# A change to a kernel

A Trainium2 kernel in raw Bass. Each change is traced through the code before it is run; then its result is given, and at the end why.

## The inputs

From the reference program:

~~~python
D_MODEL = 1024
BATCH = 1
SEQ = 512
DEPTH = 1
N_MOD = 6
EPS = 1e-6
GM_CHUNK = 128
GM_HEAD = 128
GM_GROUPS = D_MODEL // GM_HEAD
GM_WIDTH = GM_GROUPS * GM_HEAD
SSM_INNER = 2 * D_MODEL
SSM_HEAD_DIM = 64
SSM_HEADS = SSM_INNER // SSM_HEAD_DIM
SSM_GROUPS = 8
SSM_STATE = 128
SSM_CONV = 4
SSM_CHUNK = 128
CONV_DIM = SSM_INNER + 2 * SSM_GROUPS * SSM_STATE
D_FF = 4 * D_MODEL
IN_SIZES = (GM_WIDTH, GM_WIDTH, SSM_INNER, CONV_DIM, SSM_HEADS, D_MODEL, D_MODEL)
IN_WIDTH = sum(IN_SIZES)
CHUNK = 64
D_MIX = D_MODEL
D_POOL = D_MIX // 2
POOL_WINDOWS = (2, 4, 8, 16)
N_POOL_GROUPS = len(POOL_WINDOWS)
POOL_GROUP = D_POOL // N_POOL_GROUPS
D_RWKV = D_MIX - D_POOL
RWKV_HEAD = 64
N_RWKV_HEADS = D_RWKV // RWKV_HEAD
DECAY_LORA = 64
AAA_LORA = 64
D_SHIFT = 3 * D_RWKV + DECAY_LORA + AAA_LORA
D_IN = 2 * D_POOL + D_SHIFT + D_RWKV
NORM_EPS = 1e-6
GN_EPS = 64e-5
_drawn_inputs = setup_inputs
def setup_inputs(seed=0):
    out = dict(first_inputs(seed))
    for name, value in second_inputs(seed + 1).items():
        if name != "x":
            out[name + "_2"] = value
    return out
def setup_inputs(seed=0):
    import zlib
    import numpy as np
    out = dict(_drawn_inputs(seed))
    spreads = {}
    factors = {'b_mod': 2.683,
     'gm_norm_w': 8.0,
     'gm_bs': 3.859,
     'conv_b': 8.0,
     'd_skip': 5.315,
     'ssm_norm_w': 5.3,
     'pool_scale_2': 3.527,
     'a0_2': 3.133,
     'k_k_2': 6.323,
     'gn_gain_2': 3.035,
     'gn_bias_2': 7.32}
    for name, (base, spread) in spreads.items():
        noise = np.random.default_rng([zlib.crc32(name.encode()), seed]).standard_normal(out[name].shape)
        drawn = base * np.exp(spread * noise) if base else spread * noise
        out[name] = jnp.asarray(drawn.astype(out[name].dtype))
    for name, factor in factors.items():
        out[name] = (out[name] * factor).astype(out[name].dtype)
    return out
~~~

## The kernel

This version passes the check below. Parts that the changes do not touch are left out, as marked.

~~~python
from contextlib import ExitStack
import concourse.bass as bass
from concourse import mybir
F32 = mybir.dt.float32
F32R = mybir.dt.float32r
BF16 = mybir.dt.bfloat16
U8 = mybir.dt.uint8
ALU = mybir.AluOpType
ACTF = mybir.ActivationFunctionType
P = 128
EM05 = 0.6065306597126334
T = 512
NC = 4
D = 1024
KT = 8
# ... lines 16 to 25 left out
K7 = (0, 1, 2, 4, 5, 6, 3)
def build_program(nc, A, out, blocks):
# ... lines 28 to 37 left out
    XT = sb("XT", [P, KT, T])
    ident = sb("ident", [P, P])
    ones = sb("ones", [P, P])
# ... lines 41 to 51 left out
    small = sb("small", [P, 64])
    cact = sb("cact", [P, 8])
    raw = [sb(f"raw{i}", [P, KT, 128]) for i in range(3)]
    whi = [sb(f"whi{i}", [P, KT, 128], F32R) for i in range(3)]
    wlo = [sb(f"wlo{i}", [P, KT, 128], F32R) for i in range(3)]
    Hh = sb("Hh", [P, KT, T], F32R)
    Hl = sb("Hl", [P, KT, T], F32R)
    tmp = [sb(f"tmp{i}", [P, T]) for i in range(3)]
    acc = sb("acc", [P, T])
    rb = sb("rb", [P, T])
    EPS, GEPS, warm = small[:, 0:1], small[:, 1:2], small[:, 60:61]
# ... lines 63 to 112 left out
    OT, = region(0, ("OT", [P, NC, D]))
    PS = ctx.enter_context(nc.psum_tensor("PS", [P, 8, T], F32))
    BK = [PS[:, i, :] for i in range(8)]
# ... lines 116 to 129 left out
    for name, ap, n in (("pool_scale_2", vec("pool_scale_2"), 4), ("shift_mu_2", vec("shift_mu_2"), 13),
                        ("w0_2", vec("w0_2"), 4), ("a0_2", vec("a0_2"), 4), ("k_k_2", vec("k_k_2"), 4),
                        ("k_a_2", vec("k_a_2"), 4),
                        ("r_k_2", A["r_k_2"].rearrange("a (n q) d -> (a n) (q d)", q=2), 4),
# ... lines 134 to 144 left out
    def cols(w, c0, n=128, k0=0, kt=KT):
        return w[k0 * 128:(k0 + kt) * 128, c0:c0 + n].rearrange("(k p) n -> p k n", p=P)
    W_IN, W_MOD, W2 = A["w_in"][0], A["w_mod"][0], A["w_in_2"][0]
    tiles, tile0 = [], {}
    def weight(name, *aps):
        tile0[name] = len(tiles)
        tiles.extend(aps)
    weight(("dt", 0), cols(W_IN, OFF["dt"]))
    for g in range(8):
        for j, c0 in enumerate((OFF["x"] + g * 256, OFF["x"] + g * 256 + 128, OFF["b"] + g * 128, OFF["c"] + g * 128)):
            weight(("cv", 4 * g + j), cols(W_IN, c0))
        for j in range(2):
            weight(("z", 2 * g + j), cols(W_IN, OFF["z"] + g * 256 + j * 128))
    for kind in ("v", "u", "ga", "gb"):
        for m in range(8):
            weight((kind, m), cols(W_IN, OFF[kind] + m * 128))
    for m in range(8):
        weight(("ba", m), cols(A["w_branch_gm"][0], m * 128))
    for m in range(8):
        weight(("b2", m), cols(A["w_branch_ssm"][0], m * 128, k0=8))
    for m in range(8):
        weight(("b1", m), cols(A["w_branch_ssm"][0], m * 128))
    for m in range(8):
        weight(("wo", m), cols(A["w_out"][0], m * 128))
    for f in range(2):
        for m in range(16):
            weight(("f1", 16 * f + m), cols(A["w_ff1"][0], (16 * f + m) * 128))
        for m in range(8):
            weight(("f2", 8 * f + m), cols(A["w_ff2"][0], m * 128, k0=16 * f), cols(A["w_ff2"][0], m * 128, k0=16 * f + 8))
    weight(("lr", 0), cols(W2, OFF2["lr"]))
    for n, m in ORDER2:
# ... lines 176 to 184 stand in the diff
    N_PAR2 = 16 * 11
    N_BC, N_WS, N_W2 = N_PAR2 + 64, N_PAR2 + 80, N_PAR2 + 128
    s_const, s_par, s_par2 = sem("s_const"), sem("s_par"), sem("s_par2")
    s_x = [sem(f"s_xl{c}") for c in range(NC)]
    s_wm = [sem(f"s_wm{i}") for i in range(8)]
    s_raw = [sem(f"s_raw{i}") for i in range(3)]
    s_mraw = s_wm[4:6]
    s_whi, s_wlo, s_tile = sem("s_whi"), sem("s_wlo"), sem("s_tile")
    s_dve, s_act, s_pool = sem("s_dve_own"), sem("s_act_own"), sem("s_pool_own")
    s_pt, s_pc = sem("s_par_turned"), sem("s_par_cols")
    s_rx, s_xt0, s_xrs, s_xsp = sem("s_row_x"), sem("s_xt0"), sem("s_x_rstd"), sem("s_x_spread")
# ... lines 196 to 209 left out
    s_xt, s_sq, s_acc, s_sums, s_sqrt, s_rstd = (sem(n) for n in ("s_xt", "s_sq", "s_acc", "s_sums", "s_sqrt", "s_rstd"))
# ... lines 211 to 214 left out
    s_m2, s_xr, s_x2 = sem("s_masks"), sem("s_x_row"), sem("s_x2")
# ... lines 216 to 222 left out
    s_q, s_qa, s_qd, s_p, s_pv, s_pe = (sem(n) for n in ("s_q", "s_q_act", "s_q_dve", "s_p", "s_p_act", "s_p_dve"))
    s_s, s_sc, s_sb, s_y, s_yc = (sem(n) for n in ("s_s", "s_sc", "s_sb", "s_y", "s_yc"))
    s_gm, s_gmd, s_gs, s_gn = (sem(n) for n in ("s_gm", "s_gmd", "s_gs", "s_gn"))
    s_gt, s_pu, s_pg, s_pm, s_py = (sem(n) for n in ("s_gt", "s_pool_u", "s_pool_g", "s_pool_m", "s_pool_y"))
    s_xo, s_xg, s_o8 = sem("s_xo"), sem("s_xg"), sem("s_o8")
    s_ott, s_ot, s_od, s_out = sem("s_out_turned"), sem("s_ot_act"), sem("s_ot_dve"), sem("s_out")
    ring, freed_by = {}, [(s_xt0, 8)] * 3
    def turn(name, sm, value, bank=None):
        b = len(ring) % 3 if bank is None else bank
        ring[name] = (BK[b], *freed_by[b])
        freed_by[b] = (sm, value)
# ... lines 234 to 257 left out
    for q in range(29, 32):
        turn(("mod", q), s_mcol, q + 1)
    for i, kind in enumerate(("b2", "b1")):
        for m in range(8):
            turn((kind, m), s_mb, 8 * i + m + 1)
    for m in range(8):
        turn(("wo", m), s_xt, m + 1)
    turn(("sums", 0), s_sqrt, 1)
    turn(("spread", 0), s_nb, 8)
    for f in range(2):
        for m in range(16):
            turn(("f1", 16 * f + m), s_relu, 16 * f + m + 1)
        for m in range(8):
            turn(("f2", 8 * f + m), s_xt, 8 + 8 * f + m + 1)
    turn(("sums", 1), s_sqrt, 2, 1)
    turn(("sums", 2), s_rstd, 3, 2)
    turn(("spread", 1), s_nb, 16, 1)
    turn(("spread", 2), s_xr, 1, 2)
# ... lines 276 to 281 left out
    def turn2(name, sm, value):
        nonlocal nt2
        turn(name, sm, value, nt2 % 2)
        nt2 += 1
    turn2(("lr", 0), s_pad, 1)
    for f, window in enumerate(WINDOWS):
        turn(("dw", f), s_sgm, 2 * f + 1, 2)
        turn(("da", f), s_sgm, 2 * f + 2, 2)
        if f > 1:
            turn(("pm", f - 2), s_py, f - 1, 2)
        turn(("hk", f), s_ks, f + 1, 2)
        turn(("hv", f), s_bo, f + 1, 2)
        for n, m in window:
            name = (n + "2", m)
            if n == "ga":
                turn2(name, s_pg, m + 1)
            elif n == "gb":
                turn2(name, s_gt, m + 1)
            else:
                turn2(name, s_pad, padn[name])
    turn(("pm", 2), s_py, 3, 2)
# ... lines 303 to 313 stand in the diff
        pads[("r2", f)] = (1, (s_pu, f - 1) if f > 1 else (s_shift, shiftn[("r2", 0)]) if f else (s_shift, 1))
        pads[("v2", f)] = (0, (s_shift, shiftn[("k2", f)]))
        pads[("ua2", f)] = (2, (s_pu, f) if f else (s_m2, 16 + 3))
    def pad_of(name):
        return Z[f"pad{pads[name][0]}"]
    def pad_free(name):
        return pads[name][1]
    c3 = lambda ap: ap.rearrange("p (c t) -> p c t", c=NC)
    c8 = lambda ap: ap.rearrange("p (c t) -> p c t", c=8)
    two = lambda ap: ap.rearrange("p (a b t) -> p a b t", a=2, b=4)
    pair = lambda b: PS[:, b:b + 2, 0:256].rearrange("p a (b t) -> p a b t", b=4)
    h4 = lambda ap: ap.rearrange("p (h d) -> p h d", h=4)
    DT, AA, CU, NCU, EC, WE, EL, SC = (dts[:, i, :] for i in range(8))
# ... lines 327 to 333 left out
    def sp_program(sp):
        def load(t):
            if t >= 3:
                sp.wait_ge(s_wlo, t - 2)
            kt = tiles[t].shape[1]
            sp.dma_start(raw[t % 3][:, 0:kt, :], tiles[t]).then_inc(s_raw[t % 3], 16)
        def load_mod(q):
            if q < 2:
                sp.wait_ge(s_yb, 16)
            else:
                sp.wait_ge(s_mac, q - 1)
            sp.dma_start(mbuf[q % 2][:, :, :], cols(W_MOD, (16 + q) * 128)).then_inc(s_mraw[q % 2], 16)
        def load_x(c):
            sp.dma_start(xnat[:, c, :], A["x"][0, c * 128:(c + 1) * 128, :]).then_inc(s_x[c], 16)
        def load_mod0(j):
            for i in (4 + j, j):
                sp.dma_start(wm[i][:, :, :], cols(W_MOD, i * 256, 256)).then_inc(s_wm[i], 16)
        load_x(0)
        load_x(1)
        for to, ap in fill1:
            sp.dma_start(to, ap).then_inc(s_par, 16)
# ... lines 355 to 361 left out
        for to, ap in fill2:
            sp.dma_start(to, ap).then_inc(s_par2, 16)
# ... lines 364 to 367 left out
        sp.wait_ge(s_pc, 5)
        for i, name in enumerate(("dt_bias", "a_log", "d_skip")):
            sp.dma_start(bc[:, i, :], A[name].to_broadcast([P, 32])).then_inc(s_par2, 16)
        sp.dma_start(bsb[:, :, :], A["gm_bs"].rearrange("a g i -> a (g i)").to_broadcast([P, D])
                     .rearrange("p (g i) -> p g i", g=KT)).then_inc(s_par2, 16)
        mod_after = {tile0[name] + 2: q for q, name in enumerate(MODS)}
        for t in range(6, NT):
            load(t)
            if t == tile0[("u", 0)] + 2:
                sp.wait_ge(s_yb, 16)
                sp.dma_start(wraw[:, :, :], A["gm_ws"][0].rearrange("g i j -> i g j")).then_inc(s_par2, 16)
            if t in mod_after:
                load_mod(mod_after[t])
            if t == tile0[("lr", 0)] + 2:
                sp.wait_ge(s_relu, 1)
                sp.dma_start(Z["WU"][0:64, :], A["w_up_2"][0]).then_inc(s_par2, 16)
                sp.dma_start(Z["WU"][64:128, :], A["a_up_2"][0]).then_inc(s_par2, 16)
# ... lines 385 to 394 stand in the diff
    N_MSK = N_BD + 6 * 6 + 3 * 3
    def pool_program(pool):
        pool.memset(ident[:, :], 0.0).then_inc(s_const, 1)
        pool.wait_ge(s_const, 1)
        pool.affine_select(out=ident[:, :], in_=ident[:, :], compare_op=ALU.not_equal, fill=1.0, base=0,
                           pattern=[[-1, P]], channel_multiplier=1).then_inc(s_const, 1)
        pool.memset(ones[:, :], 1.0).then_inc(s_const, 1)
        pool.wait_ge(s_const, 3)
        pool.affine_select(out=triu[:, :], in_=ones[:, :], compare_op=ALU.is_ge, fill=0.0, base=0,
                           pattern=[[1, P]], channel_multiplier=-1).then_inc(s_const, 1)
        pool.tensor_copy(identb[:, :], ident[:, :]).then_inc(s_const, 1)
# ... lines 406 to 414 left out
        for i in range(2):
            pool.tensor_tensor(selc[:, i:i + 1], ident[:, 64 * i:64 * i + 1], ident[:, 64 * i + 32:64 * i + 33],
                               ALU.add).then_inc(s_const, 1)
        pool.wait_ge(s_const, 12)
        pool.tensor_tensor(selc[:, 0:1], selc[:, 0:1], selc[:, 1:2], ALU.add).then_inc(s_const, 1)
        own = 0
        pool.wait_ge(s_cact, 1)
        for q in range(32):
# ... lines 423 to 427 left out
            for n in (4, 2):
                pool.wait_ge(s_pool, own)
                pool.tensor_tensor(w[:, 0:n, :], w[:, 0:n, :], w[:, n:2 * n, :], ALU.add).then_inc(s_pool, 1)
# ... lines 431 to 434 left out
            pool.tensor_tensor(mac[q % 4][:, :], w[:, 0, :], w[:, 1, :], ALU.add).then_inc(s_mac, 1)
# ... lines 436 to 495 left out
    def pe_program(pe):
# ... lines 497 to 503 left out
        def gemm(name, xh, xl, base=None, at=(), order=None):
            bank, fs, fv = ring[name]
            pe.wait_ge(fs, fv)
            first, end = tile0[name], last_tile(name)
            for t in range(first, end):
                s = t % 3
                kt = tiles[t].shape[1]
                pe.wait_ge(s_whi, t + 1)
                pe.wait_ge(s_wlo, t + 1)
                for k in (order or range(kt)):
                    kk = (t - first) * KT + k
                    at_k = order.index(k) if order else kk
                    if base is not None:
                        pe.wait_ge(s_hi, base + at_k + 1)
                        pe.wait_ge(s_lo, base + at_k + 1)
                    pe.matmul(bank[:, :], whi[s][:, k, :], xh[:, kk, :], start=kk == 0, stop=False)
                    pe.matmul(bank[:, :], whi[s][:, k, :], xl[:, kk, :], start=False, stop=False)
                    last = pe.matmul(bank[:, :], wlo[s][:, k, :], xh[:, kk, :], start=False,
                                     stop=t == end - 1 and k == (order or range(kt))[-1])
                    if k == (order or range(kt))[-1]:
                        last.then_inc(s_tile, 1)
                    if k in at:
                        step()
            return bank
# ... lines 528 to 568 left out
        def part(t, *ks):
            bank = ring[(("dt", 0), ("cv", 0), ("cv", 1))[t]][0]
            pe.wait_ge(s_whi, t + 1)
            pe.wait_ge(s_wlo, t + 1)
            for k in ks:
# ... lines 574 to 577 left out
                last = pe.matmul(bank[:, :], wlo[t][:, k, :], Hh[:, k, :], start=False, stop=k == KT - 1)
            if k == KT - 1:
                last.then_inc(s_tile, 1)
# ... lines 581 to 706 left out
        def mod_total(q):
            bank, fs, fv = ring[("mod", q)]
# ... lines 709 to 720 left out
        def v_turn(m):
            bank, fs, fv = ring[("vt", m)]
# ... lines 723 to 783 left out
        def sums(n, src, sq, ac):
            bank, fs, fv = ring[("sums", n)]
            pe.wait_ge(fs, fv)
            pe.wait_ge(s_sq, sq)
            pe.wait_ge(s_acc, ac)
            for c in range(NC):
                ms = pe.matmul(bank[:, c:c + 1], src[:, c * 128:(c + 1) * 128], ones[:, 0:1], start=True, stop=True)
            ms.then_inc(s_sums, 1)
        def spread(n, src):
            bank, fs, fv = ring[("spread", n)]
            pe.wait_ge(fs, fv)
            pe.wait_ge(s_diag, n + 1)
            pe.matmul(bank[:, :], ones[:, :], src[:, :], start=True, stop=True).then_inc(s_spread, 1)
# ... lines 797 to 808 left out
        def low_rank(f, q, name):
            bank, fs, fv = ring[(name, f)]
            pe.wait_ge(fs, fv)
            pe.matmul(bank[:, :], Z["WU"][q:q + 64, f * 128:(f + 1) * 128], Z["LR"][q:q + 64, :],
                      start=True, stop=True).then_inc(s_dw, 1)
        def head_sums(name, src):
            bank, fs, fv = ring[name]
            pe.wait_ge(fs, fv)
            pe.matmul(bank[:, :], bd[:, :], src[:, :], start=True, stop=True).then_inc(s_hs, 1)
        def pooled(m):
            bank, fs, fv = ring[("pm", m)]
            pe.wait_ge(fs, fv)
# ... lines 821 to 846 left out
        def rwkv(f):
# ... lines 848 to 867 left out
            pe.wait_ge(s_pe, 2 * f)
# ... lines 869 to 954 left out
            for c in range(1, 7):
                if c == 1:
                    pe.wait_ge(s_pv, f + 1)
                    pe.wait_ge(s_pe, 2 * f + 1)
# ... lines 959 to 967 left out
                if c == 2:
                    for j in range(4):
                        for par, h in QUADS:
                            pe.matmul(BK[5 + par][HALF[h], j * 64:(j + 1) * 64], nat(Vn, par, h, j), mat(RK, par, h, j),
                                      start=j == 0, stop=False, skip_group_check=True)
                if c == 3:
                    for j in range(4):
                        for par, h in QUADS:
                            pe.matmul(BK[5 + par][HALF[h], j * 64:(j + 1) * 64], QG[HALF[par], h, j, 1, :],
                                      mat(RB, par, h, j), start=False, stop=False, skip_group_check=True)
                yield
            pe.wait_ge(s_sb, 2 * f + 2)
            pe.wait_ge(s_pe, 2 * f + 2)
            for c in range(1, 8):
                j, par = divmod(c, 2)
                ms = pe.matmul(BK[5 + par][:, j * 64:(j + 1) * 64], Sb[:, c, :], Rp[:, c, :], start=False, stop=c >= 6,
                               skip_group_check=True)
# ... lines 985 to 992 left out
            yield
            yield
        gemm(("lr", 0), Hh, Hl, B_H3)
        for f in range(4):
            main[0] = prep(f)
            for n, m in WINDOWS[f]:
                gemm((n + "2", m), Hh, Hl, None, ALL)
            drain()
            side[0] = rwkv(f)
        step()
        pooled(3)
# ... lines 1004 to 1039 stand in the diff
        def step(n=1):
            for _ in range(n):
                next(side[0], DONE)
                next(main[0], DONE)
        def drain():
            for _ in side[0]:
                pass
        def hi(t):
            if t >= NT:
                return
            s = t % 3
            kt = tiles[t].shape[1]
            act.wait_ge(s_raw[s], 16 * (t // 3 + 1))
            if t >= 3:
                act.wait_ge(s_tile, t - 2)
            act.activation(whi[s][:, 0:kt, :], raw[s][:, 0:kt, :], ACTF.Copy).then_inc(s_whi, 1)
        def slot(name):
            for t in range(tile0[name], last_tile(name)):
                hi(t + 2)
        def bank_of(name):
            act.wait_ge(s_tile, last_tile(name))
            return ring[name][0]
        def x_square(c):
            act.wait_ge(s_x[c], 16)
            act.activation(xs[:, c, :], xnat[:, c, :], ACTF.Square, accum_out=small[:, 4 + c:5 + c]).then_inc(s_rx, 1)
# ... lines 1065 to 1071 left out
        act.activation(small[:, 4:8], small[:, 4:8], ACTF.Sqrt, bias=EPS, scale=1.0 / D).then_inc(s_rx, 1)
        def mod_row(n):
# ... lines 1074 to 1076 left out
            act.activation(mrow[n % 2][:, :], BK[3 + n % 3][:, 0:256], ACTF.Copy).then_inc(s_mrow, 1)
        def h_hi(m):
            act.wait_ge(s_hb, m + 1)
            act.wait_ge(s_modc, 2 * (m // 2) + 2)
            act.activation(Hh[:, m, :], tmp[m % 3][:, :], ACTF.Identity, bias=modc[:, m:m + 1]).then_inc(s_hi, 1)
# ... lines 1082 to 1092 left out
        def dt_steps():
            for s in range(48):
                if s == 0:
                    act.wait_ge(s_tile, 1)
                    act.wait_ge(s_lo, 8)
                    act.activation(tmp[0][0:32, :], ring[("dt", 0)][0][0:32, :], ACTF.Copy).then_inc(s_dta, 1)
# ... lines 1099 to 1101 left out
                if s == 4:
# ... lines 1103 to 1105 left out
                    act.activation(DT, DT, ACTF.Exp, scale=-1.0).then_inc(s_dta, 1)
# ... lines 1107 to 1109 left out
                if s == 18:
                    act.wait_ge(s_dtt, 2)
                    act.activation(EL, BK[7][:, 128:256], ACTF.Exp).then_inc(s_dta, 1)
                    act.activation(cumb[0:96, :], BK[6][0:96, :], ACTF.Copy).then_inc(s_dta, 1)
                if s == 19:
                    act.activation(et[0:96, :], BK[6][0:96, :], ACTF.Exp).then_inc(s_dta, 1)
                    act.wait_ge(s_dta, 8)
                    act.activation(expb[0:96, :], et[0:96, :], ACTF.Copy).then_inc(s_dta, 1)
# ... lines 1118 to 1120 left out
                if s == 24:
                    act.wait_ge(s_dtv, 8)
                    act.activation(cumb[32:64, :], er[32:64, :], ACTF.Copy).then_inc(s_dta, 1)
                    act.activation(midb[64:96, :], er[64:96, :], ACTF.Copy).then_inc(s_dta, 1)
                if s == 28:
                    act.wait_ge(s_dtv, 11)
                    act.activation(cumb[64:96, :], er[64:96, :], ACTF.Copy).then_inc(s_dta, 1)
                if s == 30:
                    act.wait_ge(s_dtv, 9)
                    act.activation(expb[32:64, :], et[32:64, :], ACTF.Copy).then_inc(s_dta, 1)
                    act.activation(midb[64:96, :], et[64:96, :], ACTF.Copy).then_inc(s_dta, 1)
                if s == 34:
                    act.wait_ge(s_dtv, 12)
                    act.activation(expb[64:96, :], et[64:96, :], ACTF.Copy).then_inc(s_dta, 1)
                yield
        def conv(q):
# ... lines 1137 to 1139 left out
            for k in range(KT):
                if k == 0:
# ... lines 1142 to 1144 left out
                    act.activation(xr[q % 2][:, 3:T + 3], bank[:, :], ACTF.Copy).then_inc(s_cx, 1)
                if k == 1:
# ... lines 1147 to 1150 left out
                    act.activation(a[:, :], bank[:, :], ACTF.Identity, scale=cw(3, tile),
                                   bias=col("conv_b", tile)).then_inc(s_ca, 1)
# ... lines 1153 to 1158 left out
        def gate_z(i):
            g, j = divmod(i, 2)
            for k in range(KT):
                if k == 0:
# ... lines 1163 to 1165 left out
                    act.activation(CF[g % 2][4 + j][:, :], bank[:, :], ACTF.Tanh, scale=0.5).then_inc(s_ct, 1)
                yield
        def ssd(g):
            def decays(c, i):
# ... lines 1170 to 1176 left out
                for h in (2 * i, 2 * i + 1):
                    cc = c * 32 + g * 4 + h
                    e = act.activation(dec[n % 2][:, h * 128:(h + 1) * 128], BK[3][:, h * 128:(h + 1) * 128], ACTF.Exp,
                                       bias=NCU[:, cc:cc + 1])
                if i == 1:
                    e.then_inc(s_dec, 1)
            def natural(c):
# ... lines 1184 to 1187 left out
                act.activation(xn[n % 2][:, :], BK[4][:, :], ACTF.Copy).then_inc(s_xn, 1)
# ... lines 1189 to 1197 left out
        def tile_steps(name, n):
            for k in range(n):
                step()
                if k == 2:
                    slot(name)
# ... lines 1203 to 1220 left out
        def v_copy(m):
            act.wait_ge(s_vt, m + 1)
            act.activation(V[:, :, m * 128:(m + 1) * 128], c3(ring[("vt", m)][0][:, :]), ACTF.Copy).then_inc(s_v, 1)
        for m in range(KT):
# ... lines 1225 to 1232 left out
            act.activation(tmp[m % 3][:, :], bank[:, :], ACTF.Gelu_apprx_tanh).then_inc(s_vg, 1)
# ... lines 1234 to 1237 left out
        for c in range(NC):
# ... lines 1239 to 1243 left out
            act.activation(wraw[:, :, :].rearrange("p g i -> p (g i)"), V[:, c, :], ACTF.Square,
                           accum_out=small[:, 16 + c:17 + c]).then_inc(s_vsq, 1)
        act.wait_ge(s_vsq, 4)
        act.activation(small[:, 16:20], small[:, 16:20], ACTF.Sqrt, bias=EPS, scale=1.0 / D).then_inc(s_vsq, 1)
        def y_root(b):
            act.wait_ge(s_ysum, b + 1)
            act.activation(nrm[b][:, :], BK[5 + b][:, :], ACTF.Sqrt, bias=EPS, scale=1.0 / 1024).then_inc(s_yrt, 1)
        for m in range(KT):
# ... lines 1252 to 1258 left out
            act.activation(tmp[m % 2][:, :], bank[:, :], ACTF.Gelu_apprx_tanh).then_inc(s_ug, 1)
            for i in (2 * m, 2 * m + 1):
                if i >= 8:
                    act.wait_ge(s_ysum, 1)
                act.activation(sqb[i % 8][:, :], YB[:, i, :], ACTF.Square).then_inc(s_ysq, 1)
# ... lines 1264 to 1287 left out
        for m in range(KT):
            act.activation(Hh[:, m, :], YB[:, m, :], ACTF.Copy).then_inc(s_hi, 1)
        for m in range(KT):
            slot(("b2", m))
        for m in range(KT):
            slot(("b1", m))
            act.wait_ge(s_mm, m + 1)
            if m == 0:
                act.wait_ge(s_tile, last_tile(("b2", 7)))
            act.activation(R2h[:, m, :], GA[:, m, :], ACTF.Copy).then_inc(s_hi, 1)
        def square(m, xt, ac):
            act.wait_ge(s_xt, xt)
            if m == 0:
                act.activation(acc[:, :], XT[:, 0, :], ACTF.Square).then_inc(s_sq, 1)
            else:
                if m >= 4:
                    act.wait_ge(s_acc, ac + m - 3)
                act.activation(tmp[m % 3][:, :], XT[:, m, :], ACTF.Square).then_inc(s_sq, 1)
# ... lines 1306 to 1309 left out
        act.activation(warm, EPS, ACTF.Sqrt).then_inc(s_act, 1)
        act.wait_ge(s_sums, 1)
        act.activation(small[:, 24:28], ring[("sums", 0)][0][:, 0:4], ACTF.Sqrt, bias=EPS,
                       scale=1.0 / D).then_inc(s_sqrt, 1)
        for m in range(KT):
            act.wait_ge(s_nb, m + 1)
            if m == 0:
                act.wait_ge(s_tile, last_tile(("b1", 7)))
            act.activation(Hh[:, m, :], tmp[m % 3][:, :], ACTF.Identity, bias=modc[:, 24 + m:25 + m]).then_inc(s_hi, 1)
        for f in range(2):
            for m in range(16):
# ... lines 1321 to 1330 left out
                if f == 1 and m == 0:
                    act.wait_ge(s_tile, last_tile(("f2", 7)))
                act.activation(YBh[:, m, :], q[:, :], ACTF.Copy).then_inc(s_hi, 1)
            for m in range(KT):
                slot(("f2", 8 * f + m))
                if f == 1:
                    act.wait_ge(s_xt, 16 + m + 1)
                    for i, to in enumerate((acc, rb)):
                        scale = 1.0 if i == 0 else col("final_norm_w", m)
                        if m == 0:
                            b = to
                        else:
                            n = 2 * (m - 1) + i
                            b = tmp[n % 3]
                            act.wait_ge(s_acc, 7 + max(n - 2, 0)) if n >= 3 else act.wait_ge(s_lo, B_FF + 32)
                        act.activation(b[:, :], XT[:, m, :], ACTF.Square, scale=scale).then_inc(s_sq, 1)
        act.activation(warm, EPS, ACTF.Sqrt).then_inc(s_act, 1)
        act.wait_ge(s_sums, 2)
        act.activation(small[:, 24:28], ring[("sums", 1)][0][:, 0:4], ACTF.Sqrt, bias=EPS,
                       scale=1.0 / D).then_inc(s_sqrt, 1)
        act.wait_ge(s_x2, 1)
        act.activation(small[:, 28:32], small[:, 28:32], ACTF.Sqrt, bias=EPS, scale=1.0 / D).then_inc(s_sqrt, 1)
        for m in range(KT):
            act.wait_ge(s_nb, 8 + m + 1)
            if m == 0:
                act.wait_ge(s_tile, last_tile(("f2", 15)))
            act.activation(Hh[:, m, :], tmp[m % 3][:, :], ACTF.Copy).then_inc(s_hi, 1)
        act.wait_ge(s_spread, 3)
        act.activation(Z["YT"][:, :], ring[("spread", 2)][0][:, :], ACTF.Copy).then_inc(s_xr, 1)
        def pad_in(name):
            bank = bank_of(name)
            act.wait_ge(*pad_free(name))
            act.activation(pad_of(name)[:, 16:], bank[:, :], ACTF.Copy).then_inc(s_pad, 1)
        def gate_a(m):
            bank = bank_of(("ga2", m))
            act.wait_ge(s_py, m)
            act.activation(tmp[2][:, :], bank[:, :], ACTF.Silu).then_inc(s_pg, 1)
        def gate_b(m):
            bank = bank_of(("gb2", m))
            act.wait_ge(s_gn, m)
            act.activation(Z["GT"][:, :], bank[:, :], ACTF.Silu).then_inc(s_gt, 1)
        L = EM05
        def low_rank(f, i):
# ... lines 1374 to 1376 left out
            act.activation((WSG, WA)[i][:, :], ring[(("dw", "da")[i], f)][0][:, :], ACTF.Sigmoid,
                           bias=col(("w0_2", "a0_2")[i], f)).then_inc(s_sgm, 1)
        def prep(f):
            fx = Z[f"fx{f % 2}"]
            late = 4 if f == 0 else 0
            for s in range(8 * len(WINDOWS[f])):
# ... lines 1383 to 1393 left out
                if s == late + 4:
                    act.wait_ge(s_cs, 3 * f + 1)
                    act.activation(fx[:, 8:16], fx[:, 0:8], ACTF.Exp, scale=-L).then_inc(s_dx, 1)
                    act.wait_ge(s_cs, 3 * f + 2)
                    act.activation(fx[:, 16:24], c8(WCS[:, :])[:, :, 63], ACTF.Exp, scale=-L).then_inc(s_dx, 1)
                if s == late + 5:
                    act.activation(WIP[:, :], WCS[:, :], ACTF.Exp, scale=L).then_inc(s_dx, 1)
                if s == late + 6:
                    act.wait_ge(s_cs, 3 * f + 3)
                    act.wait_ge(s_dx, 5 * f + 3)
                    act.activation(WCS[:, :], WCS[:, :], ACTF.Exp, scale=-L).then_inc(s_dx, 1)
                    act.activation(WSG[:, :], WSG[:, :], ACTF.Exp, scale=-L).then_inc(s_dx, 1)
                if s == 8:
                    pad_in(("k2", f))
                if s == 12:
                    act.wait_ge(s_kk, f + 1)
                    act.wait_ge(s_keys, f)
                    act.activation(tmp[1][:, :], WKK[:, :], ACTF.Square).then_inc(s_kq, 1)
# ... lines 1412 to 1422 left out
        def natural(f, i, dst):
# ... lines 1424 to 1426 left out
            act.activation(dst, BK[7][:, :], ACTF.Copy).then_inc(s_nat, 1)
        def rwkv(f):
            KA, QG, Pb, Sb, CS = (Z[n] for n in ("KA", "QG", "Pb", "Sb", "CS"))
            act.wait_ge(s_q, f)
            act.activation(c8(Z["Xx"][:, :]), Z["id64"][:, :].unsqueeze(1).to_broadcast([P, 8, 64]),
                           ACTF.Copy).then_inc(s_id, 1)
# ... lines 1433 to 1438 left out
            act.activation(KA[0:64, :, :, 1, :], BK[5][0:64, :].rearrange("p (j h v) -> p j h v", j=4, h=2),
                           ACTF.Copy).then_inc(s_avc, 1)
            act.wait_ge(s_nt, 4 * f + 2)
            act.activation(KA[:, :, :, 0, :], BK[7][:, :].rearrange("p (j h k) -> p j h k", j=4, h=2),
                           ACTF.Copy).then_inc(s_nat, 1)
            yield
            for q in range(1, 6):
                n = 5 * f + q
                act.wait_ge(s_lw, 2 * n - 1)
                if q == 1:
                    act.wait_ge(s_gn, f)
                act.activation(Z["Ww"][:, :].rearrange("p (a t) -> p a t", a=2), PS[:, 3:5, 0:256],
                               ACTF.Copy).then_inc(s_ww, 1)
                act.wait_ge(s_lw, 2 * n)
                act.activation(Z["Tt"][:, :].rearrange("p (a t) -> p a t", a=2), PS[:, 5:7, 0:256],
                               ACTF.Copy).then_inc(s_ww, 1)
# ... lines 1455 to 1460 left out
            act.activation(QG[0:64, :, :, :, :].rearrange("p h j a t -> p h (j a t)"), PS[0:64, 3:5, :],
                           ACTF.Copy).then_inc(s_qa, 1)
# ... lines 1463 to 1465 left out
            for h in range(2):
                hs = slice(64 * h, 64 * h + 64)
                e = act.activation(Pb[hs, :, hs].rearrange("p (j a) t -> p a j t", a=2), pair(3)[hs, :, :, :], ACTF.Copy)
# ... lines 1469 to 1471 left out
            for c in range(1, 7):
                if c == 4:
                    act.wait_ge(s_sc, 6 * f + 3)
                    for h in range(2):
                        hs = slice(64 * h, 64 * h + 64)
                        e = act.activation(Sb[hs, 1:5, hs], CS[hs, 1:5, :], ACTF.Copy)
# ... lines 1478 to 1480 left out
            for h in range(2):
                hs = slice(64 * h, 64 * h + 64)
                e = act.activation(Sb[hs, 5:8, hs], CS[hs, 5:8, :], ACTF.Copy)
            e.then_inc(s_sb, 1)
            act.wait_ge(s_y, f + 1)
            act.wait_ge(s_gn, f)
            act.activation(Z["YT"][:, :].rearrange("p (j a t) -> p a j t", j=4, a=2), pair(5), ACTF.Copy).then_inc(s_yc, 1)
            yield
            act.wait_ge(s_gmd, f + 1)
            act.activation(Z["Ww"][:, :], Z["YT"][:, :], ACTF.Square).then_inc(s_gs, 1)
            yield
            act.wait_ge(s_gm, 2 * f + 2)
            act.activation(Z["Ww"][:, :], BK[7][:, :], ACTF.Sqrt, bias=GEPS, scale=1.0 / 64).then_inc(s_gs, 1)
            yield
            yield
        slot(("lr", 0))
        for f in range(4):
            main[0] = prep(f)
            for n, m in WINDOWS[f]:
                tile_steps((n + "2", m), KT)
            drain()
            side[0] = rwkv(f)
        gate_a(3)
        step()
        def y_hi(m):
            act.wait_ge(s_py, m + 1) if m < 4 else act.wait_ge(s_gn, m - 3)
            act.activation(Hh[:, m, :], Y[:, m, :], ACTF.Copy).then_inc(s_hi, 1)
        act.wait_ge(s_tile, last_tile(("ga2", 3)))
        for m in K7:
            y_hi(m)
        for m in range(6):
# ... lines 1512 to 1536 stand in the diff
        def own(ins):
            nonlocal nown
            ins.then_inc(s_dve, 1)
            nown += 1
        def step(n=1):
            for _ in range(n):
                next(side[0], DONE)
                next(main[0], DONE)
        def drain():
            for _ in side[0]:
                pass
        def lo(t):
# ... lines 1549 to 1552 left out
            v.wait_ge(s_whi, t + 1)
            if t >= 3:
                v.wait_ge(s_tile, t - 2)
            v.tensor_tensor(wlo[s][:, 0:kt, :], raw[s][:, 0:kt, :], whi[s][:, 0:kt, :].bitcast(F32),
                            ALU.subtract).then_inc(s_wlo, 1)
        def slot(name):
            for t in range(tile0[name], last_tile(name)):
                lo(t + 2)
        def bank_of(name):
            v.wait_ge(s_tile, last_tile(name))
            return ring[name][0]
        def split_lo(dst, src, hi):
            return v.tensor_tensor(dst, src, hi.bitcast(F32), ALU.subtract)
        def cols_of(ps, dst, n, scale):
            v.tensor_scalar(dst[:, 0:n], ps, scale, None, ALU.mult).then_inc(s_pc, 1)
        v.memset(small[:, 0:1], 1e-6).then_inc(s_pc, 1)
        v.memset(small[:, 1:2], 64e-5).then_inc(s_pc, 1)
        v.wait_ge(s_pt, 1)
        cols_of(BK[7][:, 384:512], pcB, 128, 1.0)
        def x_copy(m):
            v.wait_ge(s_xtt, m + 1)
            v.tensor_copy(XT[:, m, :], BK[m][:, :]).then_inc(s_xt0, 1)
# ... lines 1575 to 1577 left out
        v.reciprocal(small[:, 4:8], small[:, 4:8]).then_inc(s_xrs, 1)
        for m in (3, 4, 5, 6):
            x_copy(m)
        def h_cols(j):
            v.wait_ge(s_ms, 2 * j + 2)
            v.scalar_tensor_tensor(out=opc[:, 2 * j:2 * j + 2], in0=BK[6][:, 4 * j:4 * j + 2], scalar=1.0,
                                   in1=colr("b_mod", 8 + 2 * j, 2), op0=ALU.add, op1=ALU.add).then_inc(s_modc, 1)
            v.tensor_tensor(modc[:, 2 * j:2 * j + 2], BK[6][:, 4 * j + 2:4 * j + 4], colr("b_mod", 2 * j, 2),
                            ALU.add).then_inc(s_modc, 1)
# ... lines 1587 to 1595 left out
        def h_lo(m):
            v.wait_ge(s_hi, m + 1)
            v.wait_ge(s_modc, 2 * (m // 2) + 2)
            v.scalar_tensor_tensor(out=Hl[:, m, :], in0=tmp[m % 3][:, :], scalar=modc[:, m:m + 1],
                                   in1=Hh[:, m, :].bitcast(F32), op0=ALU.add, op1=ALU.subtract).then_inc(s_lo, 1)
# ... lines 1601 to 1622 left out
        def dt_steps():
            for s in range(48):
                if s == 2:
                    v.wait_ge(s_dtt, 1)
                    v.wait_ge(s_par2, N_BC)
                    v.tensor_tensor(c4(SC), c4(dtT[:, 0:128]), bcast(0), ALU.add).then_inc(s_dtv, 1)
# ... lines 1629 to 1631 left out
                if s == 6:
                    v.wait_ge(s_dta, 4)
                    v.tensor_scalar(CU, DT, 1.0, None, ALU.add).then_inc(s_dtv, 1)
# ... lines 1635 to 1646 left out
                if s == 11:
# ... lines 1648 to 1652 left out
                    v.scalar_tensor_tensor(out=DT, in0=SC, scalar=0.0, in1=AA, op0=ALU.max, op1=ALU.add).then_inc(s_dtv, 1)
# ... lines 1654 to 1659 left out
                if s == 20:
# ... lines 1661 to 1663 left out
                    v.tensor_tensor(WE, BK[7][:, 128:256], NCU, ALU.add).then_inc(s_dtv, 1)
# ... lines 1665 to 1716 left out
        def mod_total(q):
            v.wait_ge(s_mtot, q + 1)
            v.tensor_tensor(modc[:, 16 + q:17 + q], ring[("mod", q)][0][:, 0:1], colr("b_mod", 16 + q, 1),
                            ALU.add).then_inc(s_mcol, 1)
        def ssd(g):
# ... lines 1722 to 1746 left out
            def state_next(c):
# ... lines 1748 to 1753 left out
                else:
# ... lines 1755 to 1757 left out
                    v.tensor_tensor(to[:, :], to[:, :], BK[5][:, 0:256], ALU.add).then_inc(s_st, 1)
# ... lines 1759 to 1788 left out
        def tile_steps(name, n, at=4):
            for k in range(n):
                step()
                if k == at:
                    slot(name)
# ... lines 1794 to 1894 left out
        def add_square(to, b, sq, ac):
            v.wait_ge(s_sq, sq)
            if ac > 1:
                v.wait_ge(s_acc, ac - 1)
            v.tensor_tensor(to[:, :], to[:, :], b[:, :], ALU.add).then_inc(s_acc, 1)
# ... lines 1900 to 1959 left out
        v.tensor_tensor(sc4(1), ring[("sums", 2)][0][:, 0:4], sc4(0), ALU.mult).then_inc(s_rstd, 1)
# ... lines 1961 to 1973 left out
        def x_scaled(m):
            v.wait_ge(s_xr, 1)
            v.scalar_tensor_tensor(out=XT[:, m, :], in0=XT[:, m, :], scalar=col("final_norm_w", m), in1=Z["YT"][:, :],
                                   op0=ALU.mult, op1=ALU.mult).then_inc(s_x2, 1)
        own(v.tensor_scalar(Z["omka"][:, :], colr("k_a_2", 0, 4), -1.0, 1.0, ALU.mult, ALU.add))
        v.wait_ge(s_m2, N_C0)
        def shift(name, tile, dst):
# ... lines 1981 to 1986 left out
            v.scalar_tensor_tensor(out=dst[:, :], in0=d[:, :], scalar=col("shift_mu_2", tile), in1=b[:, 16:],
                                   op0=ALU.mult, op1=ALU.add).then_inc(s_shift, 1)
        def prep(f):
# ... lines 1990 to 1993 left out
            for s in range(8 * len(WINDOWS[f])):
# ... lines 1995 to 2019 left out
                if s == 14:
                    v.wait_ge(s_hs, 2 * f + 1)
                    v.tensor_scalar(q[:, :], ring[("hk", f)][0][:, :], 1e-24, None, ALU.max).then_inc(s_ks, 1)
# ... lines 2023 to 2086 left out
        def rwkv(f):
# ... lines 2088 to 2121 left out
            v.tensor_tensor(CS[:, 1:9, :].rearrange("p (j a) t -> p a j t", a=2), pair(5),
                            fx[:, 24:32].rearrange("p (j a) -> p a j", a=2).unsqueeze(3).to_broadcast([P, 2, 4, 64]),
                            ALU.mult).then_inc(s_pe, 1)
            yield
            yield
            for c in range(1, 7):
                v.wait_ge(s_s, 6 * f + c)
                v.wait_ge(s_pe, 2 * f + 1)
                v.scalar_tensor_tensor(out=CS[:, c + 1, :], in0=BK[7][:, 0:64], scalar=fx[:, 24 + c:25 + c],
                                       in1=CS[:, c + 1, :], op0=ALU.mult, op1=ALU.add).then_inc(s_sc, 1)
                if c == 2:
                    v.wait_ge(s_p, 3 * f + 3)
                    v.tensor_tensor(Z["Rp"][:, :, :].rearrange("p (j a) t -> p a j t", a=2), pair(3),
                                    KR[:, 1, :].rearrange("p (j a t) -> p a j t", j=4, a=2), ALU.add).then_inc(s_pe, 1)
# ... lines 2136 to 2139 left out
            v.scalar_tensor_tensor(out=YT[:, :], in0=BK[7][:, :], scalar=-1.0 / 64, in1=YT[:, :], op0=ALU.mult,
                                   op1=ALU.add).then_inc(s_gmd, 1)
# ... lines 2142 to 2151 left out
            own(v.scalar_tensor_tensor(out=YT[:, :], in0=YT[:, :], scalar=col("gn_bias_2", f), in1=Z[f"BO{f % 2}"][:, :],
                                       op0=ALU.add, op1=ALU.add))
            v.wait_ge(s_dve, nown)
            v.wait_ge(s_gt, f + 1)
            v.tensor_tensor(Y[:, 4 + f, :], YT[:, :], Z["GT"][:, :], ALU.mult).then_inc(s_gn, 1)
# ... lines 2157 to 2159 left out
        def pool_sum(m, i):
# ... lines 2161 to 2168 left out
            own(v.tensor_tensor(others[i % 2][:, 16:], src[:, 16:], src[:, 16 - n:T + 16 - n], ALU.add))
# ... lines 2170 to 2181 left out
        def pool_y(m):
            v.wait_ge(s_pm, m + 1)
            v.wait_ge(s_pg, m + 1)
            v.scalar_tensor_tensor(out=Y[:, m, :], in0=ring[("pm", m)][0][:, :], scalar=col("pool_scale_2", m),
                                   in1=tmp[2][:, :], op0=ALU.mult, op1=ALU.mult).then_inc(s_py, 1)
        slot(("lr", 0))
        for f in range(4):
            main[0] = prep(f)
            for n, m in WINDOWS[f]:
                tile_steps((n + "2", m), KT)
            drain()
            side[0] = rwkv(f)
        step()
        pool_y(3)
        def y_lo(m, at):
            v.wait_ge(s_hi, B_Y + at + 1)
# ... lines 2198 to 2230 stand in the diff
        pool_program(nc.gpsimd)
        pe_program(nc.tensor)
        act_program(nc.scalar)
        dve_program(nc.vector)
_INS = [
    "x", "c", "w_mod", "b_mod", "w_in", "gm_norm_w", "gm_ws", "gm_bs", "conv_w", "conv_b", "dt_bias", "a_log", "d_skip",
    "ssm_norm_w", "w_branch_gm", "w_branch_ssm", "w_out", "w_ff1", "w_ff2", "final_norm_w", "norm_gain_2",
    "w_in_2", "pool_w_2", "pool_scale_2", "shift_mu_2", "w0_2", "w_up_2", "a0_2", "a_up_2", "k_k_2", "k_a_2", "r_k_2",
    "gn_gain_2", "gn_bias_2", "w_out_2", "final_gain_2",
]
_OUTS = [((1, 512, 1024), "float32")]
def kernel(**inputs):
# ... lines 2243 to 2253 left out
    for i, (shape, dtype) in enumerate(_OUTS):
# ... lines 2255 to 2259 left out
~~~

## The check

Each version is built for the chip and then run in the instruction-level simulator with its race detector on. The run must end, and the outputs must be finite and agree with the reference within bounds. A version can fail by a data race, a semaphore race, a deadlock, NaN or inf, wrong values, a read of memory that it has not written, or a refusal by the build. The simulator fills memory that was never written with NaN and refuses most reads of bytes that still belong to an earlier tile.

## Change 1, to the kernel above

~~~diff
--- before.py
+++ after.py
@@ -176,9 +176,9 @@
         weight((n + "2", m), cols(W2, OFF2[n] + m * 128))
     for m in range(6):
         weight(("o7", m), cols(A["w_out_2"][0], m * 128, kt=7))
+    weight(("o7", 6), cols(A["w_out_2"][0], 6 * 128))
     weight(("o8", 0), A["w_out_2"][0][7 * 128:8 * 128, 0:768].rearrange("p (m n) -> p m n", n=P))
-    for m in (6, 7):
-        weight(("o7", m), cols(A["w_out_2"][0], m * 128))
+    weight(("o7", 7), cols(A["w_out_2"][0], 7 * 128))
     NT = len(tiles)
     def last_tile(name):
         return tile0[name] + (2 if name[0] == "f2" else 1)
@@ -303,11 +303,12 @@
     turn(("pm", 3), s_py, 4, 2)
     for m in range(6):
         turn2(("o7", m), s_xo, m + 1)
-    for m in range(6):
-        turn(("o8", m), s_xo, 6 + m + 1, m % 3)
-    turn(("o7", 6), s_xo, 13, 0)
-    turn(("o7", 7), s_xo, 14, 1)
-    turn(("sums", 3), s_sqrt, 4, 2)
+    O8 = (2, 4, 5, 6, 0, 1)
+    for m, fs, fv in ((0, s_py, 4), (1, s_gn, 4), (2, s_gn, 4), (3, s_gn, 4), (4, s_xo, 5), (5, s_xo, 6)):
+        ring[("o8", m)] = (BK[O8[m]], fs, fv)
+    ring[("o7", 6)] = (BK[3], s_pe, 8)
+    ring[("o7", 7)] = (BK[7], s_gn, 4)
+    LAST = (6, 0, 1, 2, 3, 4, 5, 7)
     pads = {("lr", 0): (1, (s_m2, 16 + 3))}
     for f in range(4):
         pads[("k2", f)] = (0, (s_pu, f - 1) if f > 1 else (s_shift, shiftn[("v2", 0)]) if f else (s_m2, 16 + 3))
@@ -385,10 +386,11 @@
                 sp.dma_start(Z["PW"][:, :].rearrange("p (g d) -> p g d", g=4),
                              A["pool_w_2"][0].rearrange("g c d -> c g d")).then_inc(s_par2, 16)
         for c in range(NC):
-            sp.wait_ge(s_ot, c + 1)
-            sp.wait_ge(s_od, c + 1)
-            sp.dma_start(out[0, c * 128:(c + 1) * 128, :], OT[:, c, :]).then_inc(s_out, 16)
-        sp.wait_ge(s_out, 16 * NC)
+            for half, sm in enumerate((s_ot, s_od)):
+                sp.wait_ge(sm, c + 1)
+                sp.dma_start(out[0, c * 128:(c + 1) * 128, half * 512:half * 512 + 512],
+                             OT[:, c, half * 512:half * 512 + 512]).then_inc(s_out, 16)
+        sp.wait_ge(s_out, 32 * NC)
     LEVELS = [1, 2, 4, 8, 16, 32]
     N_C0 = 16 + 3 + 4 + 2 + 4 + 9 + 2
     N_BD = N_C0 + 3
@@ -1004,36 +1006,52 @@
         for m in range(6):
             gemm(("o7", m), Hh, Hl, B_Y, ALL, K7)
         drain()
-        t = tile0[("o8", 0)]
-        s = t % 3
+        def products(bank, s, w, k, **flags):
+            pe.matmul(bank[:, :], whi[s][:, w, :], Hh[:, k, :], start=flags["start"], stop=False)
+            pe.matmul(bank[:, :], whi[s][:, w, :], Hl[:, k, :], start=False, stop=False)
+            return pe.matmul(bank[:, :], wlo[s][:, w, :], Hh[:, k, :], start=False, stop=flags["stop"])
+        t = tile0[("o7", 6)]
+        bank, fs, fv = ring[("o7", 6)]
+        pe.wait_ge(fs, fv)
         pe.wait_ge(s_whi, t + 1)
         pe.wait_ge(s_wlo, t + 1)
+        for k in K7:
+            products(bank, t % 3, k, k, start=k == K7[0], stop=False)
         pe.wait_ge(s_hi, B_Y + 8)
         pe.wait_ge(s_lo, B_Y + 8)
+        products(bank, t % 3, 7, 7, start=False, stop=True).then_inc(s_tile, 1)
+        t = tile0[("o8", 0)]
+        pe.wait_ge(s_whi, t + 1)
+        pe.wait_ge(s_wlo, t + 1)
         for m in range(6):
             bank, fs, fv = ring[("o8", m)]
             pe.wait_ge(fs, fv)
-            pe.matmul(bank[:, :], whi[s][:, m, :], Hh[:, 7, :], start=True, stop=False)
-            pe.matmul(bank[:, :], whi[s][:, m, :], Hl[:, 7, :], start=False, stop=False)
-            last = pe.matmul(bank[:, :], wlo[s][:, m, :], Hh[:, 7, :], start=False, stop=True)
-            last.then_inc(s_tile if m == 5 else s_o8, 1)
+            products(bank, t % 3, m, 7, start=True, stop=True).then_inc(s_tile if m == 5 else s_o8, 1)
+        gemm(("o7", 7), Hh, Hl)
         def turned(c, q):
-            bk = BK[(3, 4, 5, 6)[c]] if q == 0 else BK[(7, 0, 1, 3)[c]]
+            bk = BK[(0, 1, 2, 4)[c] if q == 0 else (3, 5, 6, 7)[c]]
             for j in range(4):
                 m = q * 4 + j
                 tr = pe.transpose(bk[:, j * 128:(j + 1) * 128], XT[:, m, c * 128:(c + 1) * 128], ident[:, :])
             tr.then_inc(s_ott, 1)
-        gemm(("o7", 6), Hh, Hl)
-        pe.wait_ge(s_gn, 4)
-        pe.wait_ge(s_xg, 4)
+        pe.wait_ge(s_xo, 13)
+        pe.wait_ge(s_xg, 5)
         for c in range(NC):
             turned(c, 0)
-        gemm(("o7", 7), Hh, Hl)
-        sums(3, acc, 32, 28)
+        pe.wait_ge(s_acc, 27)
+        pe.wait_ge(s_xo, 14)
+        for c in range(NC):
+            pe.matmul(BK[7][:, c:c + 1], acc[:, c * 128:(c + 1) * 128], ones[:, 0:1], start=c == 0, stop=False,
+                      skip_group_check=True)
+        pe.wait_ge(s_sq, 32)
+        for c in range(NC):
+            ms = pe.matmul(BK[7][:, c:c + 1], tmp[1][:, c * 128:(c + 1) * 128], ones[:, 0:1], start=False, stop=True,
+                           skip_group_check=True)
+        ms.then_inc(s_sums, 1)
         pe.wait_ge(s_xg, 8)
         for c in range(NC):
             if c == 3:
-                pe.wait_ge(s_ot, 1)
+                pe.wait_ge(s_sqrt, 4)
             turned(c, 1)
     def act_program(act):
         side, main = [iter(())], [iter(())]
@@ -1512,25 +1530,25 @@
             tile_steps(("o7", m), 7)
         drain()
         y_hi(7)
-        slot(("o8", 0))
-        for m in range(KT):
-            act.wait_ge(s_xo, 6 + m + 1)
-            if m == 0:
-                act.activation(acc[:, :], XT[:, 0, :], ACTF.Square).then_inc(s_sq, 1)
+        slot(("o7", 6))
+        for i, m in enumerate(LAST):
+            act.wait_ge(s_xo, 6 + i + 1)
+            if i == 0:
+                act.activation(acc[:, :], XT[:, m, :], ACTF.Square).then_inc(s_sq, 1)
             else:
-                if m >= 4:
-                    act.wait_ge(s_acc, 21 + m - 3)
-                act.activation(tmp[m % 3][:, :], XT[:, m, :], ACTF.Square).then_inc(s_sq, 1)
-            act.wait_ge(s_sq, 24 + m + 1)
+                if i >= 4:
+                    act.wait_ge(s_acc, 21 + i - 3)
+                act.activation(tmp[i % 3][:, :], XT[:, m, :], ACTF.Square).then_inc(s_sq, 1)
+            act.wait_ge(s_sq, 24 + i + 1)
             act.activation(XT[:, m, :], XT[:, m, :], ACTF.Copy, scale=col("final_gain_2", m)).then_inc(s_xg, 1)
         act.activation(warm, EPS, ACTF.Sqrt).then_inc(s_act, 1)
         act.wait_ge(s_sums, 4)
-        act.activation(small[:, 24:28], ring[("sums", 3)][0][:, 0:4], ACTF.Sqrt, bias=EPS,
+        act.activation(small[:, 24:28], BK[7][:, 0:4], ACTF.Sqrt, bias=EPS,
                        scale=1.0 / D).then_inc(s_sqrt, 1)
         act.wait_ge(s_rstd, 5)
         for c in range(NC):
             act.wait_ge(s_ott, c + 1)
-            act.activation(OT[:, c, 0:512], BK[3 + c][:, :], ACTF.Copy, scale=small[:, 24 + c:25 + c]).then_inc(s_ot, 1)
+            act.activation(OT[:, c, 0:512], BK[(0, 1, 2, 4)[c]][:, :], ACTF.Copy, scale=small[:, 24 + c:25 + c]).then_inc(s_ot, 1)
     def dve_program(v):
         side, main = [iter(())], [iter(())]
         nown = 0
@@ -2198,33 +2216,36 @@
             split_lo(Hl[:, m, :], Y[:, m, :], Hh[:, m, :]).then_inc(s_lo, 1)
         for at, m in enumerate(K7):
             y_lo(m, at)
-        for m in range(6):
-            tile_steps(("o7", m), 7)
+        def add_out(m):
             bank = bank_of(("o7", m))
             v.wait_ge(s_x2, m + 2)
             v.tensor_tensor(XT[:, m, :], XT[:, m, :], bank[:, :], ALU.add).then_inc(s_xo, 1)
+        for m in range(6):
+            tile_steps(("o7", m), 7)
+            if m < 4:
+                add_out(m)
         drain()
         y_lo(7, 7)
-        slot(("o8", 0))
-        for m in range(KT):
+        add_out(4)
+        add_out(5)
+        slot(("o7", 6))
+        for i, m in enumerate(LAST):
             if m < 6:
                 v.wait_ge(s_o8, min(m, 4) + 1)
                 if m == 5:
                     v.wait_ge(s_tile, last_tile(("o8", 0)))
                 v.wait_ge(s_xo, m + 1)
-                bank = ring[("o8", m)][0]
+                v.tensor_tensor(XT[:, m, :], XT[:, m, :], ring[("o8", m)][0][:, :], ALU.add).then_inc(s_xo, 1)
             else:
-                bank = bank_of(("o7", m))
-                v.wait_ge(s_x2, m + 2)
-            v.tensor_tensor(XT[:, m, :], XT[:, m, :], bank[:, :], ALU.add).then_inc(s_xo, 1)
-            if m > 0:
-                add_square(acc, tmp[m % 3], 24 + m + 1, 21 + m)
+                add_out(m)
+            if 0 < i < 7:
+                add_square(acc, tmp[i % 3], 24 + i + 1, 21 + i)
         v.wait_ge(s_sqrt, 4)
         v.reciprocal(small[:, 24:28], small[:, 24:28]).then_inc(s_rstd, 1)
         v.wait_ge(s_rstd, 5)
         for c in range(NC):
             v.wait_ge(s_ott, 4 + c + 1)
-            v.tensor_scalar(OT[:, c, 512:1024], BK[(7, 0, 1, 3)[c]][:, :], small[:, 24 + c:25 + c], None,
+            v.tensor_scalar(OT[:, c, 512:1024], BK[(3, 5, 6, 7)[c]][:, :], small[:, 24 + c:25 + c], None,
                             ALU.mult).then_inc(s_od, 1)
     with ctx:
         sp_program(nc.sync)
~~~

### Trace

1. Hunks in diff order.
 - Weight list: `("o7",6)` moves before `("o8",0)`.
 - Ring: o8 banks become `O8 = (2, 4, 5, 6, 0, 1)` with hand-written free conditions. o7/6 goes to BK[3], o7/7 to BK[7], `("sums",3)` disappears, and `LAST` is added.
 - SP: each output row block is stored in two halves, and the `s_out` total becomes 32*NC.
 - PE: o7/6, o8 and o7/7 are reordered. Turned banks are (0,1,2,4) and (3,5,6,7), and the sums are split over `acc` and `tmp[1]` in BK[7].
 - ACT: order follows `LAST`, with a new bank for the root and new banks for the left half.
 - DVE: `add_out(4)` and `add_out(5)` run after `drain()`, there are seven terms and six additions in `acc`, and the right-half banks are new.

2. Tile ring. Let a = tile0[("o7",0)]. Then o7/6 = a+6, o8 = a+7, o7/7 = a+8, NT = a+9. `tile_steps` for m=0..5 prepares up to a+7, and `slot(("o7", 6))` prepares a+8 on both engines. `hi(a+8)` waits `s_tile` a+6, which o7/5 gives. PE increments `s_tile` in the order o7/5, o7/6, o8 m=5, o7/7, so `last_tile` gives a+7, a+8, a+9 for the last three. All tiles are prepared and none is skipped.

3. Does DVE's delay of two additions starve PE? o7/4 needs the bank of o7/2 (`s_xo` 3) and o7/5 needs that of o7/3 (`s_xo` 4). DVE still does m<4 inside the loop. After `drain()`, DVE waits for `s_hi` B_Y+8, which ACT's `y_hi(7)` gives without `s_xo`. No cycle.

4. `s_xo` counts: o7/0..3 give 4, `add_out(4)` 5, `add_out(5)` 6. LAST then gives m=6:7, 0:8, 1:9, 2:10, 3:11, 4:12, 5:13, 7:14. ACT waits `6 + i + 1`, the same sequence. `s_x2` for m=7 is 9, which is one row scale plus eight x_scaled.

5. PE's o7/6 in BK[3] waits `s_pe` 8. The last printed reader of bank 3 is the `Rp` addition of rwkv(3), the second `s_pe` of that f, hence 8. The first seven K products use Hh/Hl parts that the o7 gemms already waited for; k=7 follows the B_Y+8 waits. Start is set only on K7[0], stop only on k=7.

6. Banks 4, 5, 6 and 7 wait for `s_gn` 4. The final Y multiplication follows the YT copy from `pair(5)` and the BK[7] mean and root reads on the chain. Bank 2 waits for `s_py` 4, the reader of pm/3, its last turn.

7. Banks 0 and 1 for o8 m=4 and m=5. The literals are `(4, s_xo, 5), (5, s_xo, 6)`. Which bank does each o7 tile hold? `turn2` uses `nt2 % 2`. The calls are lr once, then every window entry. D_IN is 3200 columns, 25 tiles of 128, so 24 besides lr. Thus o7/0 gets index n0+25, where n0 is the start of `nt2`. With n0 even: o7/0 in bank 1, o7/1 in 0, o7/2 in 1, o7/3 in 0, o7/4 in 1, o7/5 in 0. With n0 odd the banks are exchanged.

8. The initialisation of `nt2` lies in lines 276 to 281, left out. Printed neighbours point to an even start: sums/1 and spread/1 are forced into bank 1, sums/2 and spread/2 into bank 2, leaving bank 0 for lr. The lr gemm waits per k on B_H3; in bank 1 it would first wait for `s_nb` 16, defeating that. This supports n0=0 without proving it.

9. Following n0=0: o8 m=4 writes bank 0 after `s_xo` 5, the addition of o7/4, which sat in bank 1. Bank 0 still holds o7/5, read by `add_out(5)`, which gives `s_xo` 6. Does another wait order them? PE's `s_wlo` for tile a+7 comes from DVE's steps of o7/5, before the addition. `s_lo` B_Y+8 comes from `y_lo(7,7)`, also before. `s_gn` 4 is earlier too. None covers `add_out(5)`, so the start matmul and the DVE read are unordered in one bank. The PSUM page of the Trainium skill calls for guarding by bank and quadrant. The old `turn` took the condition from `freed_by`; the literals do not.

10. In time, o8 m=0..3 run first, so the DVE read may well finish before the overwrite and the values may come out right; the missing order remains.

11. Squares: i=1..6 add to `acc`, `s_acc` 22..27. i=7 writes tmp[1] after `s_acc` 25, when i=4's use ended. PE waits `s_acc` 27 and `s_sq` 32, so all eight terms count. Only column c=0 has start. By the PSUM page's rule it clears the bank's bits, columns 1..3 overwrite, and the second round adds. `s_xo` 14 has freed BK[7] from o7/7.

12. Transposes: q=0 needs XT 0..3, scaled at i=1..4, hence `s_xg` 5. `s_xo` 13 has freed 0, 1, 2 and 4. q=1 waits `s_xg` 8; banks 3, 5 and 6 were freed at 7, 10 and 11, and bank 7 waits `s_sqrt` 4, after the root's read. ACT and DVE read the matching tuples.

13. Stores: eight DMAs of 16 make 128 = 32*NC. `s_ot` guards columns 0..511, `s_od` the rest. No output element is missed.

14. Everything closes except the hand-written pairing of banks 0 and 1. It is right only if `nt2` starts odd, while the surrounding layout suggests 0. The forecast is an unordered PE write of o8 m=4 into bank 0 against DVE's read of o7/5, found by the race detector. The remaining doubt is the unseen start value; were it odd, the version should pass.

Verdict before the run: it fails with a data race (chance of passing: 36 in 100).

### Result

The version failed with a data race.

~~~text
PsumBankConflict: PSUM bank conflict (core 0): PE WRITE(PS) and the earlier DVE READ(PS) both use PSUM bank 0, partitions 0-31, and nothing orders them: the earlier instruction is DVE instruction #1187 and engine PE is only synchronized with DVE instructions through #1186.
Prior Instruction I-17156 : DVE TensorTensor wait:S[s_x2]>=7 out=[dt.float32@XT_set+2560:[[4096, 128], [1, 512]]] in=[dt.float32@XT_set+2560:[[4096, 128], [1, 512]], dt.float32@PS_set:[[4096, 128], [1, 512]]] op=AluOpType.add  update:S[s_xo]++1
Current Instruction I-11948 :  PE Matmult wait:S[s_xo]>=5 out=[dt.float32@PS_set:[[4096, 128], [1, 512]]] in=[dt.float32r@Hh_set+3584:[[4096, 128], [1, 512]], dt.float32r@whi2_set+512:[[1024, 128], [1, 128]]] start_tensor_calc=True stop_tensor_calc=False tile_size=(128, 128) tile_position=(0, 0) 
~~~

## Trying a fix

Step 9 found this fault. DVE's `s_x2` 7 and `XT_set+2560` identify `add_out(5)` reading bank 0. PE's `s_xo` 5 and `Hh_set+3584` identify o8 m=4, given bank 0 by `O8`. Each bank needs a release that is met only after its own last read; exchanging the last two banks supplies it, leaving the waits ascending.

~~~diff
--- before.py
+++ after.py
@@ -304,5 +304,5 @@
     for m in range(6):
         turn2(("o7", m), s_xo, m + 1)
-    O8 = (2, 4, 5, 6, 0, 1)
+    O8 = (2, 4, 5, 6, 1, 0)
     for m, fs, fv in ((0, s_py, 4), (1, s_gn, 4), (2, s_gn, 4), (3, s_gn, 4), (4, s_xo, 5), (5, s_xo, 6)):
         ring[("o8", m)] = (BK[O8[m]], fs, fv)
~~~

Now o8 m=4 enters bank 1 after `add_out(4)` gives `s_xo` 5, and m=5 enters bank 0 after `add_out(5)` gives 6. DVE finds both through `ring`, and the transposes reuse banks 0 and 1 only after `s_xo` 13. No count changes. The remaining risk is a fault later than the stop, in the split sums or bank 7; their printed waits close, so passing is likely. Chance of passing: 90 in 100.

The patched version passed the check.

The passing run bears out the exchange of the last two entries of `O8`; the patched version was not run on a chip. The patch cures the fault and gives up no part of the change: each of the two writes still waits for one addition, that of its own bank's previous tile. Exchanging the counts instead, `(4, s_xo, 6), (5, s_xo, 5)`, would also pair them rightly.

## Why change 1 failed

The deciding rule is in the PSUM page of the Trainium skill: a TensorE write and a VectorE read of one bank and quadrant must be ordered. Before the change, `turn` took each wait from `freed_by` for the same bank, which protected these lines. By that page a chip raises `PSUM_COLLISION` and may return wrong data if the two overlap; an earlier overwrite would also spoil o7/5. Whether they meet in time is not run.

The trace in hindsight. The forecast was right. Step 9 decided it and holds, resting on the banks of step 7. Step 7's order of calls rested partly on the left-out contents of `WINDOWS`, and step 8's even start was a guess from neighbouring turns; the bank in the message confirms what the two together give, though not each of them alone. Step 6 leaned partly on unprinted rwkv lines; the patched version's pass raises no objection to it. Step 10's view that the values may come right remains not run.

To carry over. When hand-written bank and wait pairs replace a helper that tracks who last freed each bank, work out the previous tenant of every bank, parity included, and check that the write's wait, or another wait before it, is met only after that tenant's last read.
